# A change to a kernel

A Trainium2 kernel in raw Bass. Each change is traced through the code before it is run; then its result is given, and at the end why.

## The inputs

From the reference program:

~~~python
D_MODEL = 1024
BATCH = 1
SEQ = 512
DEPTH = 2
MEM_LEN = 256
EPS = 1e-6
ATTN_HEADS = 4
ATTN_HEAD_DIM = 64
ATTN_WIDTH = ATTN_HEADS * ATTN_HEAD_DIM
DILATED_PATTERNS = ((128, 1), (512, 4), (2048, 16))
WINDOW_BLOCK = 128
ROPE_THETA = 500000.0
ROPE_DIM = ATTN_HEAD_DIM // 4
CONV_GROUPS = 4
CONV_WIDTH = D_MODEL // 4
CONV_K = 3
GDN_HEADS = 4
GDN_HEAD_DIM = 128
GDN_WIDTH = GDN_HEADS * GDN_HEAD_DIM
GDN_CONV_K = 4
GDN_CHUNK = 64
MIX_WIDTH = ATTN_WIDTH + CONV_WIDTH + GDN_WIDTH
IN_SPLITS = (ATTN_WIDTH, ATTN_WIDTH, ATTN_WIDTH,
             CONV_WIDTH, CONV_WIDTH, CONV_WIDTH,
             GDN_WIDTH, GDN_WIDTH, GDN_WIDTH, GDN_HEADS, GDN_HEADS, GDN_WIDTH)
IN_WIDTH = 3 * ATTN_WIDTH + 3 * CONV_WIDTH + 4 * GDN_WIDTH + 2 * GDN_HEADS
XATTN_HEADS = 4
XATTN_HEAD_DIM = D_MODEL // XATTN_HEADS
XATTN_WIDTH = XATTN_HEADS * XATTN_HEAD_DIM
FFN_HIDDEN = -(-8 * D_MODEL // (3 * 256)) * 256
GRID_W = 64
CTX_LEN = 256
HEAD_DIM = 64
ROPE_THETA_2 = 10000.0
def setup_inputs(seed=0):
    out = dict(first_inputs(seed))
    for name, value in second_inputs(seed + 1).items():
        if name != "x":
            out[name + "_2"] = value
    return out
def setup_inputs(seed=0):
    import zlib
    import numpy as np
    out = dict(_drawn_inputs(seed))
    spreads = {}
    factors = {'gdn_norm': 3.819,
     'norm_xattn_pre': 2.991,
     'norm_xattn_post': 2.98,
     'norm_ffn_pre': 2.729,
     'norm_ffn_post': 3.915,
     'ctx_2': 8.0,
     'c_ctx_2': 3.63,
     'mod_b_2': 8.0,
     'norm_g_2': 8.0,
     'a_q_gain_2': 8.0,
     'a_k_gain_2': 8.0,
     'b_sink_2': 8.0,
     'c_dw_b_2': 60.599,
     'c_ln_g_2': 32.172,
     'c_ln_b_2': 64.0,
     'd_rpb_2': 169.419}
    for name, (base, spread) in spreads.items():
        noise = np.random.default_rng([zlib.crc32(name.encode()), seed]).standard_normal(out[name].shape)
        drawn = base * np.exp(spread * noise) if base else spread * noise
        out[name] = __import__('jax').numpy.asarray(drawn.astype(out[name].dtype))
    for name, factor in factors.items():
        out[name] = (out[name] * factor).astype(out[name].dtype)
    return out
~~~

## The kernel

This version passes the check below. Parts that the changes do not touch are left out, as marked.

~~~python
import itertools
from contextlib import ExitStack
import numpy as np
import concourse.bass as bass
from concourse import mybir
P = 128
D = 1024
KC = D // P
S = 512
TT = S // P
M = 256
MT = M // P
# ... lines 13 to 30 left out
QG = 2 * P
# ... lines 32 to 82 left out
def packed_weights(inputs):
    blocks = []
    for name, l, c0, n in weight_chunks():
# ... lines 86 to 88 left out
        blocks.append(w.reshape(-1, P, P))
    blocks = np.concatenate(blocks)
    tiles = blocks.reshape(-1, KC, P, P).transpose(0, 2, 1, 3)
# ... lines 92 to 248 left out
        assert key not in self.jobs, key
# ... lines 250 to 273 left out
            self.mark(("bank_filled", *key), "w_used", self.tiles)
        return self.sem("w_used"), 1
def build(nc, dram, out, book):
# ... lines 277 to 289 left out
    with ctx:
# ... lines 291 to 336 left out
        with ExitStack() as u1:
            g_qkv = sb(u1, "g_qkv", [P, 12, S])
            g_gate = sb(u1, "g_gate", [P, GH, S])
            with ExitStack() as u1a:
# ... lines 341 to 344 left out
                s_buf = sb(u1a, "s_buf", [P, 6, S])
                p_t = sb(u1a, "p_t", [P, TT, S])
# ... lines 347 to 380 left out
        with ExitStack() as u4:
            cT = sb(u4, "cT", [P, KC, M])
            with ExitStack() as u5:
# ... lines 384 to 388 left out
                with ExitStack() as u5a:
                    e_s = sb(u5a, "e_s", [P, 6, S + M])
                    e_pt = sb(u5a, "e_pt", [P, 2, 6, QG])
# ... lines 392 to 394 left out
        with ExitStack() as u7:
            d_s = sb(u7, "d_s", [P, 6, S + M])
            d_pt = sb(u7, "d_pt", [P, 2, 6, QG])
# ... lines 398 to 412 left out
        def C(name, a=0, b=None):
            at, w = cc[name]
            return con[:, at + a:at + (w if b is None else b)]
# ... lines 416 to 453 left out
        blocks = [0]
# ... lines 455 to 459 left out
        def product_steps(pe, key, inputs, kc=KC, width=P, need=None):
            outs = [claim(pe, name, *key, hold=True) for name, _, _, _ in inputs]
            for k in range(kc):
                t, b = divmod(blocks[0], KC)
# ... lines 464 to 482 left out
                blocks[0] += 1
                if k == kc - 1:
                    for name, _, _, _ in inputs:
                        book.release(name, *key)
                        book.tiles_by[(name, *key)] = blocks[0] // KC
                yield
        def group_pe(pe, jobs, need, last=True, hold=False):
            first = blocks[0] // KC
# ... lines 491 to 507 left out
            if last:
                blocks[0] += KC * len(jobs)
        def group_steps(pe, jobs, order, need, hold=False):
            first = blocks[0] // KC
            outs = [claim(pe, name, *key, hold=True) for key, (name, _, _, _) in jobs]
            waited = set()
            for k, j in order:
# ... lines 515 to 526 left out
                if k == KC - 1:
# ... lines 528 to 531 left out
                    blocks[0] += KC
                yield
        def group_tiles_pe(pe, keys, inputs, need):
            first = blocks[0] // KC
# ... lines 536 to 554 left out
            blocks[0] += KC * len(keys)
        def pre_norm_act(act, key, gain, src, hi, n, sources, before_rms=(), after=None):
# ... lines 557 to 565 left out
        def squares_act(act, key, src, n, wait=None, after=None):
# ... lines 567 to 574 left out
        def rms_act(act, key, n, scale=1.0 / D):
# ... lines 576 to 581 left out
        def sum_squares_dve(dve, key, n, after=None, count=KC):
# ... lines 583 to 605 left out
        def pre_norm_dve(dve, key, gain, src, hi, lo, n, after=None):
# ... lines 607 to 612 left out
        def post_norm_act(act, key, y, after=None, rms=True):
# ... lines 614 to 657 left out
        def split_act(act, src, c, key, n=S, hi=None):
            act.activation((a_hi if hi is None else hi)[:, c, :n], src, ACT.Copy).then_inc(*done("hi", *key, c))
        def split_dve(dve, src, c, key, n=S, hi=None, lo=None):
            dve.wait_ge(*when("hi", *key, c))
            dve.tensor_tensor((a_lo if lo is None else lo)[:, c, :n], src,
                              (a_hi if hi is None else hi)[:, c, :n].bitcast(f32), ALU.subtract)\
# ... lines 664 to 674 left out
        def att_turn_pe(pe, key, u, unit, s):
            pe.wait_ge(*when("p", *key, u))
            c = 0
            for i, (k0, nk, _, _) in enumerate(unit["parts"]):
                b = claim(pe, "pt", *key, u, i)
                for j in range(nk // P):
                    mm = pe.transpose(b[:, P * j:P * j + P], s[:, u % s.shape[1], c:c + P], ident)
                    c += P
                mm.then_inc(*filled("pt", *key, u, i))
        def att_values_pe(pe, key, units, us, terms):
            for u in us:
                for i in range(len(units[u]["parts"])):
                    pe.wait_ge(*when("pt_in", *key, u, i))
            lanes = {units[u]["lane"]: units[u]["head"] for u in us}
            spans = {}
            for u in us:
                for k0, nk, _, _ in units[u]["parts"]:
                    for kt in range(k0 // P, (k0 + nk) // P):
                        q0 = units[u]["q0"]
                        lo, hi = spans.get(kt, (q0, q0))
                        spans[kt] = (min(lo, q0), max(hi, q0 + P))
            order = sorted(spans, key=lambda kt: spans[kt][0] - spans[kt][1])
            base = units[us[0]]["q0"]
            for o in range(len(terms[0][1](0, lanes[0]))):
                b = claim(pe, "o", *key, us[-1], o)
                for n, (kt, (pt, vt)) in enumerate(itertools.product(order, terms)):
                    lo, hi = spans[kt]
                    for lane, head_no in lanes.items():
                        v = vt(kt, head_no)[o]
                        rows = v.shape[-1]
                        mm = pe.matmul(b[rows * lane:rows * lane + rows, lo - base:hi - base], v,
                                       pt(lane, kt, kt + 1, lo - base, hi - base)[:, 0, :],
                                       start=n == 0, stop=n == len(order) * len(terms) - 1, skip_group_check=True)
                mm.then_inc(*filled("o", *key, us[-1], o))
        def group_end(units, u):
            return u == len(units) - 1 or units[u + 1]["group"] != units[u]["group"]
        def group_of(units, u):
            return [v for v in range(u + 1) if units[v]["group"] == units[u]["group"]]
# ... lines 713 to 719 stand in the diff
            steps = [list(range(u, u + lanes)) for u in range(0, len(units), lanes)]
            ahead = s.shape[1] // lanes - 1
            pending = None
            for i in range(len(steps) + ahead + 1):
                if at and i in at:
                    at[i]()
                for event in (need_at or {}).get(i, ()):
# ... lines 727 to 732 stand in the diff
                if last and i >= len(steps) + ahead - 1:
                    last[i - (len(steps) + ahead - 1)]()
                turns = [i - ahead] if 0 <= i - ahead < len(steps) else []
                if turn_first and i >= len(steps):
                    if i == len(steps):
                        for step in range(i - ahead, i - ahead + turn_first):
                            for v in steps[step]:
                                att_turn_pe(pe, key, v, units[v], s)
                    if i - len(steps) < turn_first:
                        turns = []
                if pending is not None:
                    att_values_pe(pe, key, units, group_of(units, pending), terms)
                    pending = None
                for step in turns:
                    for v in steps[step]:
                        att_turn_pe(pe, key, v, units[v], s)
                if 0 <= i - ahead < len(steps) and group_end(units, steps[i - ahead][-1]):
                    pending = steps[i - ahead][-1]
            if fill:
                for _ in fill:
                    pass
        def att_col(u, i):
            return col[:, 16 + 8 * (u % 2) + i:17 + 8 * (u % 2) + i]
        def attention_dve(dve, key, units, s, before=None, between=None):
            ns = s.shape[1]
            def maxima(u):
                parts = units[u]["parts"]
                if u >= ns:
                    dve.wait_ge(*when("bank_filled", "pt", *key, u - ns, len(units[u - ns]["parts"]) - 1))
                c = 0
                for i, (k0, nk, _, mask) in enumerate(parts):
                    b = bank(dve, "s", *key, u, i)
                    m = C("zero").broadcast_to([P, nk]) if mask is None else mask
                    if i:
                        dve.wait_ge(*when("s_in", *key, u, i - 1))
                    first = units[u]["sink"] if units[u].get("sink") is not None else -3.0e38
                    dve.tensor_tensor_reduce(s[:, u % ns, c:c + nk], b[:, :nk], m, 1.0,
                                             att_col(u, i - 1) if i else first, ALU.add, ALU.max,
                                             att_col(u, i))\
                       .then_inc(*freed("s", *key, u, i, also=("s_in", *key, u, i)))
                    c += nk
                dve.wait_ge(*when("s_in", *key, u, len(parts) - 1))
                if u >= 2:
                    dve.wait_ge(*when("p", *key, u - 2))
                dve.tensor_scalar(att_col(u, 2), att_col(u, len(parts) - 1), -1.0, None, ALU.mult)\
                   .then_inc(*done("max", *key, u))
            def divide(u):
                n = sum(nk for _, nk, _, _ in units[u]["parts"])
                dve.wait_ge(*when("exp", *key, u))
                if units[u].get("sink") is not None:
                    dve.tensor_tensor(att_col(u, 3), att_col(u, 3), att_col(u, 5), ALU.add)\
                       .then_inc(*done("sum_sink", *key, u))
                    dve.wait_ge(*when("sum_sink", *key, u))
                dve.reciprocal(att_col(u, 4), att_col(u, 3)).then_inc(*done("rsum", *key, u))
                dve.wait_ge(*when("rsum", *key, u))
                dve.tensor_scalar(s[:, u % ns, :n], s[:, u % ns, :n], att_col(u, 4), None, ALU.mult)\
                   .then_inc(*done("p", *key, u))
            for u in range(len(units) + 1):
                if u < len(units):
                    if before:
                        before(u)
                    maxima(u)
                if u:
                    divide(u - 1)
                if between:
                    between(u)
        def attention_act(act, key, units, s, pt, take, between=None, behind=None, split=False):
            ns = s.shape[1]
            ahead = ns - lanes_of(units)
            pending = None
            for u in range(len(units) + ahead + 1):
                if u < len(units):
                    n = sum(nk for _, nk, _, _ in units[u]["parts"])
                    act.wait_ge(*when("max", *key, u))
                    if units[u].get("sink") is not None:
                        act.activation(att_col(u, 5), units[u]["sink"], ACT.Exp, bias=att_col(u, 2))\
                           .then_inc(*done("exp_sink", *key, u))
                    act.activation(s[:, u % ns, :n], s[:, u % ns, :n], ACT.Exp, bias=att_col(u, 2),
                                   accum_out=att_col(u, 3)).then_inc(*done("exp", *key, u))
                if between:
                    between(u)
                if pending is not None:
                    take(act, pending)
                    pending = None
                v = u - ahead
                if 0 <= v < len(units):
                    unit = units[v]
                    for i, (k0, nk, _, _) in enumerate(unit["parts"]):
                        b = bank(act, "pt", *key, v, i)
                        base = units[group_of(units, v)[0]]["q0"]
                        q0 = unit["q0"] - base
                        act.activation(pt(unit["lane"], k0 // P, (k0 + nk) // P, q0, q0 + P),
                                       b[:, :nk].rearrange("p (k q) -> p k q", q=P), ACT.Copy)\
                           .then_inc(*(done("pt_hi", *key, v, i) if split
                                       else freed("pt", *key, v, i, also=("pt_in", *key, v, i))))
                    if group_end(units, v):
                        pending = v
                if behind:
                    behind(u)
        def pair_tiles(buffer):
            return lambda lane, k0, k1, q0, q1: buffer[:, lane, k0:k1, q0:q1]
        JOBS = [job for job in in_jobs() if job[0][:2] != "gg"]
        GDN = [n for n, _, _ in JOBS if n[:2] in ("gk", "gq", "gv")]
        def g_index(name):
            return 3 * int(name[2]) + {"gq": 0, "gk": 1, "gv": 2}[name[:2]]
        def conv_index(name):
            return int(name[2]) + {"gq": 0, "gk": 4, "gv": 8}[name[:2]]
        def att_units(l):
            units = []
            for c in range(AH // 2):
                for t in range(TT):
                    for lane in range(2):
                        lo = AD * lane
                        q = a_qk[lo:lo + AD, 2 * c, P * t:P * t + P]
                        k = a_qk[lo:lo + AD, 2 * c + 1, 0:P * (t + 1)]
                        units.append({"head": 2 * c + lane, "lane": lane, "group": (c, t // 2), "q0": P * t,
                                      "parts": [(0, P * (t + 1), [(q, k)], cmask[:, P * (TT - 1 - t):S])]})
            return units
        att_pt = pair_tiles(p_t[:, :, :].rearrange("p a b -> p (a b)").rearrange("p (l k q) -> p l k q", l=2, q=QG))
        def in_product_pe(pe, l):
            together = 0
            if l:
                together = 3
                group_pe(pe, [((l,), (name, a_hi, a_lo, S)) for name, _, _ in JOBS[:together]],
                         inputs_ready(("mix", l)))
            for i, (name, _, width) in enumerate(JOBS):
                if i < together:
                    continue
                steps = product_steps(pe, (l,), [(name, a_hi, a_lo, S)], width=width,
                                      need=inputs_ready(("mix", l)) if i == 0 else None)
                if name == "ak0":
                    l2_sums = l2_sums_pe(pe, l)
                for k, _ in enumerate(steps):
                    if name in ("ak0", "av0"):
# ... lines 867 to 961 left out
        def gate_steps(pe, l):
            for h in range(GH):
                yield from product_steps(pe, (l,), [(f"gg{h}", a_hi, a_lo, S)])
        GATE_BLOCKS = [2, 3, 3, 4, 3, 3, 4, 4, 3, 3]
        def gate_unit(h):
            ended = [i for i in range(len(GATE_BLOCKS)) if sum(GATE_BLOCKS[:i + 1]) >= KC * (h + 1)][0]
# ... lines 968 to 982 left out
        def att_between_act(act, l):
            units = att_units(l)
            after = len(units) + s_buf.shape[1] - lanes_of(units)
            def between(u):
# ... lines 987 to 992 left out
            return between
# ... lines 994 to 1018 left out
        def att_between_dve(dve, l):
            short = short_conv_steps(dve, l, 1)
            def between(u):
# ... lines 1022 to 1024 left out
            return between
# ... lines 1026 to 1052 left out
        def rope_att_dve(dve, l, i):
# ... lines 1054 to 1056 left out
            dve.tensor_tensor(s_buf[:, i % 2, :], b[:, :], rope_t[:, 1, :], ALU.mult)\
# ... lines 1058 to 1062 left out
            dve.tensor_tensor(a_qk[:, i, :], a_qk[:, i, :], s_buf[:, i % 2, :], ALU.add)\
# ... lines 1064 to 1069 left out
        def att_take_act(l):
            def take(act, u):
                c, half = att_units(l)[u]["group"]
                b = bank(act, "o", "att", l, u, 0)
                act.activation(tmp[:, c, QG * half:QG * half + QG], b[:, :QG], ACT.Copy)\
                   .then_inc(*freed("o", "att", l, u, 0, also=("att_out", l, c, half)))
            return take
# ... lines 1077 to 1099 left out
        def rstd_pe(pe, key, n, hold=False):
# ... lines 1101 to 1178 left out
        MIX_GROUP = 3
        MIX_ORDER = [(k, j) for half in (range(KC // 2), range(KC // 2, KC)) for j in range(MIX_GROUP) for k in half]
        def gdn_pe(pe, l):
# ... lines 1182 to 1240 left out
            fill = group_steps(pe, [(("mix_post", l, c), ("y", a_hi, a_lo, S)) for c in range(MIX_GROUP)],
                               MIX_ORDER, inputs_ready(("out", l)), hold=True)
            for n in range(TT):
                tok = slice(P * n, P * n + P)
                st = state[:, (n - 1) % 2, :]
                if n:
# ... lines 1247 to 1252 left out
                    next(fill)
# ... lines 1254 to 1262 left out
                next(fill)
# ... lines 1264 to 1279 left out
            next(fill)
            out_sums_pe(pe, l, TT - 1)
            next(fill)
            out_row_pe(pe, l, TT - 1)
            for _ in fill:
# ... lines 1285 to 1444 left out
        def gdn_dve(dve, l):
# ... lines 1446 to 1453 left out
            def products(n):
# ... lines 1455 to 1464 left out
                op.then_inc(*done("blocks", l, n))
                dve.wait_ge(*when("blocks", l, n))
# ... lines 1467 to 1842 left out
        def even_units():
            units = []
            for x in range(2):
                for c in range(CC):
                    for t in range(TT + MT):
                        for lane in range(2):
                            h, lo = 2 * c + lane, AD * lane
                            qt = e_q[lo:lo + AD, CC * x + c, P * t:P * t + P]
                            k = e_kd[lo:lo + AD, 2 * x + h // 4, :]
                            parts = [(S, M, [(qt, k[:, CTX])], None)]
                            if t < TT:
                                a, z = (0, TT) if x == 0 else (max(0, t - 1), min(TT, t + 2))
                                mask = bmask[:, P * (a - t + 1):P * (z - t + 1)] if x else None
                                parts.insert(0, (P * a, P * (z - a), [(qt, k[:, P * a:P * z])], mask))
                            units.append({"head": QH * x + h, "lane": lane, "group": (CC * x + c, t // 2), "q0": P * t,
                                          "sink": G("sink", h) if x else None, "parts": parts})
            return units
        def even_values(kt, h):
            x, g = h // QH, (h % QH) // 4
            return [e_vt[:, kt, P * x + AD * g:P * x + AD * g + AD]]
        def even_take(units):
            def take(act, u):
                c, third = units[u]["group"]
                b = bank(act, "o", "even", u, 0)
                act.activation(e_q[:, c, QG * third:QG * third + QG], b[:, :QG], ACT.Copy)\
                   .then_inc(*freed("o", "even", u, 0, also=("e_out", c, third)))
            return take
# ... lines 1870 to 1885 left out
        def even_gate_take_act(act, u):
            c = even_gate_ended(u)
            if c is not None:
# ... lines 1889 to 1895 left out
        def even_gate_high_act(act, u):
            c = even_gate_ended(u)
            if c is not None and c < KC - 1:
# ... lines 1899 to 1904 left out
        def even_gate_split_dve(dve, u):
            c = even_gate_ended(u - 1)
            if c is not None:
# ... lines 1908 to 2018 left out
        def odd_gate_steps(pe):
            for name in ODD_GATE:
                yield from product_steps(pe, (1,), both(name)[:1])
# ... lines 2022 to 2193 left out
        def odd_units():
            units = []
            for c in range(CC):
                for t in range(TT):
                    for lane in range(2):
                        h, lo = 2 * c + lane, AD * lane
                        q = d_q[lo:lo + AD, c, P * t:P * t + P]
                        at = GW * (NROW - 1 - 2 * t)
                        units.append({"head": h, "lane": lane, "group": (c, t // 2), "q0": P * t,
                                      "parts": [(0, S, [(q, d_k[lo:lo + AD, c, LAT])], bias_of(h)[:, at:at + S]),
                                                (S, M, [(q, d_k[lo:lo + AD, c, CTX])], None)]})
            return units
# ... lines 2206 to 2218 left out
        def odd_take(act, u):
            c, half = u // (2 * TT), u // TT % 2
            b = bank(act, "o", "odd", u, 0)
            act.activation(d_q[:, c, QG * half:QG * half + QG], b[:, :QG], ACT.Copy)\
               .then_inc(*freed("o", "odd", u, 0, also=("d_out", c, half)))
            if half and c + 2 < CC:
                act.wait_ge(*when("s_in", "odd", u, 0))
# ... lines 2226 to 2239 left out
                    load_bias(act, h)
            if u == ODD_LAST:
                for c in range(2):
                    conformer_silu_act(act, c)
                    odd_silu_act(act, c)
            if u == ODD_LAST + 4:
                for c in range(1, CC):
                    odd_high_act(act, c)
                odd_silu_act(act, CC)
        def odd_out_act(act):
            for c in range(CC, KC):
                if c + 1 < KC:
                    odd_silu_act(act, c + 1)
                odd_high_act(act, c)
        def odd_out_dve(dve):
            def gated(c):
                dve.wait_ge(*(when("c_silu", c) if c < CC else when("d_out", c - CC, 1)))
                dve.wait_ge(*when("odd_gate", c))
                dve.tensor_tensor(odd_value(c), odd_value(c), odd_gate(c), ALU.mult).then_inc(*done("odd_gated", c))
            def low(c):
                split_dve(dve, odd_value(c), c, ("d_mix",), hi=b_hi, lo=b_lo)
            for c in range(2):
                gated(c)
            low(0)
            for c in range(2, CC):
                gated(c)
            for c in range(1, CC):
                low(c)
            lo_after(dve, f"{ODD_GATE[2 * CC - 1]}/lat", 1)
            for c in range(CC, KC):
                gated(c)
                if c > CC:
                    low(c - 1)
            low(KC - 1)
# ... lines 2274 to 2280 stand in the diff
            even_out_pe(pe)
            warm_pe(pe, 2, "m2", 1)
            ssq_pe(pe, ("m2", 1, "lat"), S)
            ctx_ssq_pe(pe, 1)
            warm_pe(pe, 1, "m2_rstd", 1)
            rstd_pe(pe, ("m2", 1, "lat"), S)
            ctx_rstd_pe(pe, 1)
            warm_pe(pe, 1, "odd_in")
            odd_in_pe(pe)
# ... lines 2290 to 2296 stand in the diff
                             VAR_STEPS[1] + 1: lambda: book.release("c_var")})
            group_tiles_pe(pe, [(1, 0), (1, 1)], [("d_y", b_hi, b_lo, S)], inputs_ready(("d_mix",)))
            for c in range(2, KC):
                product(pe, (1, c), [("d_y", b_hi, b_lo, S)])
            warm_pe(pe, 1, "final_sq")
            last_ssq_pe(pe, ("final",))
            warm_pe(pe, 1, "final")
            rstd_pe(pe, ("final",), S)
        def second_act(act):
            act.wait_ge(*when("bank_filled", "y", "f_post", DEPTH - 1, KC - 1))
            act.dma_start(cT[:, :, :], dram["ctxT"]).then_inc(*loaded("c_in2"))
            act.dma_start(rope_t[:, :, :], dram["axial"]).then_inc(*loaded("axial"))
            act.dma_start(bmask[:, :], dram["band_mask"]).then_inc(*loaded("bmask"))
            even_begin_act(act)
            even_in_act(act)
            attention_act(act, ("even",), even_units(), e_s, pair_tiles(e_pt), even_take(even_units()),
                          between=lambda u: (even_gate_take_act(act, u), even_tail_act(act, u)),
                          behind=lambda u: even_gate_high_act(act, u))
            even_gate_act(act)
            load_sqrt_act(act)
            odd_squares_act(act)
            rms_act(act, ("m2", 1, "lat"), S)
            ctx_rms_act(act, 1)
            hi_after(act, "e_y/lat", 0, KC - 1)
            mod_high_act(act, 1, PARTS[0])
            mod_high_act(act, 1, PARTS[1], 0, 2)
            for name, *_ in OJ[:2]:
                hi_after(act, f"{name}/lat", 1)
            mod_high_act(act, 1, PARTS[1], 2)
            odd_in_act(act)
            attention_act(act, ("odd",), odd_units(), d_s, pair_tiles(d_pt), odd_take,
                          between=lambda u: (odd_gate_take_act(act, u), conformer_between_act(act, u),
                                             odd_tail_act(act, u)),
                          behind=lambda u: odd_gate_high_act(act, u))
            odd_out_act(act)
            load_sqrt_act(act)
            for c in range(KC):
                hi_after(act, "d_y", 1, min(c, KC - 1 - SPLIT))
                act.wait_ge(*when("h3", c))
                if c >= 2:
                    act.wait_ge(*when("sq_added", "final", c - 2))
                act.activation(sq[:, c % 2, :], hT[:, c, :], ACT.Square).then_inc(*done("sq", "final", c))
            rms_act(act, ("final",), S)
            for c in range(KC):
                act.wait_ge(*when("out_ready", c))
                act.dma_start(out[:, c, :], hT[:, c, :]).then_inc(*loaded("out", c))
            act.wait_ge(*when("out", KC - 1))
        def second_dve(dve):
            even_begin_dve(dve, tmp)
            even_prep_dve(dve)
            dve.wait_ge(*when("bmask"))
            attention_dve(dve, ("even",), even_units(), e_s, between=lambda u: even_gate_split_dve(dve, u))
            even_gate_dve(dve)
            mod_gain_dve(dve, 1)
            even_out_dve(dve)
            inverse_dve(dve, ("m2", 1, "lat"), S)
            ctx_inverse_dve(dve, 1)
            lo_after(dve, "e_y/lat", 0, KC - 1)
            mod_chunks_dve(dve, 1, PARTS[0])
            mod_chunks_dve(dve, 1, PARTS[1], 0, 2)
            for name, *_ in OJ[:2]:
                lo_after(dve, f"{name}/lat", 1)
            mod_chunks_dve(dve, 1, PARTS[1], 2)
            taps = conformer_dve(dve)
            attention_dve(dve, ("odd",), odd_units(), d_s,
                          before=lambda u: bias_dve(dve, u),
                          between=lambda u: (odd_gate_split_dve(dve, u), conformer_between_dve(dve, u, taps)))
            odd_out_dve(dve)
# ... lines 2365 to 2524 left out
        def x_prob_dve(dve, l, u):
            b = bank(dve, "pt", "x", l, u, 0)
            dve.wait_ge(*when("pt_hi", "x", l, u, 0))
            tok = slice(P * (u % TT), P * (u % TT) + P)
            dve.tensor_tensor(xpt_lo[:, :, tok], b[:, :M].rearrange("p (k q) -> p k q", q=P),
                              xpt_hi[:, :, tok].bitcast(f32), ALU.subtract)\
               .then_inc(*freed("pt", "x", l, u, 0, also=("pt_in", "x", l, u, 0)))
# ... lines 2532 to 2563 left out
        def x_take_act(l):
            def take(act, u):
                h = u // TT
                for o in range(2):
                    c = 2 * h + o
                    b = bank(act, "o", "x", l, u, o)
                    if c == KC // 2:
                        act.wait_ge(*when("xq_raw", l, KC - 1))
                    act.activation(xo_hi[c], b[:, :], ACT.Copy).then_inc(*done("hi", "xo", l, c))
            return take
# ... lines 2574 to 2581 left out
        def ffn_pe(pe, l):
            group_pe(pe, [((l, j), (name, a_hi, a_lo, S)) for name, j in FFN_FIRST], inputs_ready(("f", l)))
            for j in range(1, FC):
                if j > 1:
                    steps = product_steps(pe, (l, j), [("gate_p", a_hi, a_lo, S)])
                    for k, _ in enumerate(steps):
# ... lines 2588 to 2622 left out
        def ffn_act(act, l):
# ... lines 2624 to 2627 left out
            def split(j):
                act.wait_ge(*when("hidden", l, j))
                split_act(act, tmp[:, 4 * (j % 2) + 3, :], j, ("hid", l), hi=f_hi)
            for j in range(FC):
# ... lines 2632 to 2634 left out
                split(j)
# ... lines 2636 to 2707 left out
        def rope_table_dve(dve):
            two_pi = 2 * np.pi
            part1 = 6.28125
            part2 = two_pi - part1
            magic = 1.5 * 2.0 ** 23
            ang, n, r = acc[:, 0, :], acc[:, 1, :], pad[:, 0, 0:S]
            def step(op, i):
                op.then_inc(*done("rope_step", i))
                dve.wait_ge(*when("rope_step", i))
            dve.wait_ge(*when("pos"))
            step(dve.tensor_copy(r, pos[:, :]), "f")
            step(dve.tensor_scalar(ang, r, C("inv_freq"), None, ALU.mult), "ang")
            for w, quarter in ((0, 0.25), (1, 0.0)):
                step(dve.tensor_scalar(n, ang, 1 / two_pi, quarter, ALU.mult, ALU.add), (w, 0))
                step(dve.tensor_scalar(n, n, magic, None, ALU.add), (w, 1))
                step(dve.tensor_scalar(n, n, magic, None, ALU.subtract), (w, 2))
                step(dve.scalar_tensor_tensor(out=r, in0=n, scalar=-part1, in1=ang, op0=ALU.mult, op1=ALU.add), (w, 3))
                step(dve.scalar_tensor_tensor(out=r, in0=n, scalar=-part2, in1=r, op0=ALU.mult, op1=ALU.add), (w, 4))
                step(dve.tensor_scalar(r, r, two_pi * quarter, 3.1415925, ALU.add, ALU.min), (w, 5))
                dve.tensor_scalar(rope_t[:, w, :], r, -3.1415925, None, ALU.max).then_inc(*done("angle", w))
                dve.wait_ge(*when("angle", w))
        def rope_table_act(act):
            for w in range(2):
                act.wait_ge(*when("angle", w))
                act.activation(rope_t[:, w, :], rope_t[:, w, :], ACT.Sin).then_inc(*done("rope_table", w))
            act.wait_ge(*when("rope_table", 1))
        def h_before(l):
            return (lambda c: (f"h_in{c}",)) if l == 0 else (lambda c: ("h", "f_post", l - 1, c))
        block = ctx.enter_context(nc.Block())
        layers = range(DEPTH)
        @block.tensor
        def _(pe):
            for l in layers:
                in_product_pe(pe, l)
# ... lines 2742 to 2748 stand in the diff
                    product(pe, ("mix_post", l, c), [("y", a_hi, a_lo, S)])
                    if c == 4:
                        ssq_pe(pe, ("mem", l), M)
                    if c == 5:
                        rstd_pe(pe, ("mem", l), M)
                        book.go_on_at("ssq", "mem", l)
                    if c == 6:
                        for first in reversed(range(MIX_GROUP)):
                            book.release("y", "mix_post", l, first)
                        book.go_on_at("y", "mix_post", l, 0)
                memory_product_pe(pe, l)
                x_product_pe(pe, l)
                attention_pe(pe, ("x", l), x_units(l), x_s,
                             [(x_tiles(xpt_hi), x_values(xvt_hi)), (x_tiles(xpt_lo), x_values(xvt_hi)),
                              (x_tiles(xpt_hi), x_values(xvt_lo))],
                             need=[("xk_in", l, 1), ("xvt_in", l, 3), ("xq_in", l, 1)],
                             need_at={TT: [("xq_in", l, 3)], 2 * TT: [("xq_in", l, 5)], 3 * TT: [("xq_in", l, 7)]},
                             fill=x_steps(pe, l), blocks=x_blocks)
                for c in range(X_POST, KC):
                    product(pe, ("x_post", l, c), [("y", xo_hi, xo_lo, S)])
                last_ssq_pe(pe, ("x_post", l))
                warm_pe(pe, 1, "x_rstd", l)
                rstd_pe(pe, ("x_post", l), S)
                warm_pe(pe, 2, "f", l)
                ffn_pe(pe, l)
                last_ssq_pe(pe, ("f_post", l))
                warm_pe(pe, 1, "f_rstd", l)
                rstd_pe(pe, ("f_post", l), S)
                warm_pe(pe, 2, "mix", l + 1)
            second_pe(pe)
        @block.sync
        def _(sp):
            sp.dma_start(par[:, :], dram["params"]).then_inc(*loaded("params"))
            load_weights(sp)
        @block.scalar
        def _(act):
            for c in range(KC):
                act.dma_start(hT[:, c, :], dram["xT"][:, c, :]).then_inc(*loaded(f"h_in{c}"))
            act.dma_start(pos[:, :], dram["positions"].broadcast_to([P, S])).then_inc(*loaded("pos"))
            act.wait_ge(*when("col_zero"))
            act.activation(col[:, 14:15], col[:, 14:15], ACT.Copy)
            act.wait_ge(*when("params"))
            for l in layers:
                for c in range(KC):
                    high_act(act, ("mix", l), f"mix_pre{l}", hT, a_hi, S, h_before(l), c)
                    if l == 0 and c == 0:
                        split_hi(act, 1)
                split_hi(act, SPLIT)
                if l == 0:
                    act.wait_ge(*when("consts"))
                squares_act(act, ("mix", l), lambda c: hT[:, c, :], S,
                            after=(lambda c: group_after_act(act, [(name, l) for name, _, _ in JOBS[:3]], c)) if l else None)
                for name, _, _ in JOBS[:2]:
                    hi_after(act, name, l)
                rms_act(act, ("mix", l), S)
                hi_after(act, JOBS[3 if l else 2][0], l)
                rstd_act(act, ("mix", l), S)
                if l == 0:
                    rope_table_act(act)
                in_product_act(act, l)
                attention_act(act, ("att", l), att_units(l), s_buf, att_pt, att_take_act(l),
                              between=att_between_act(act, l))
                gdn_act(act, l)
                memory_act(act, l)
                memory_norm_act(act, l)
                memory_product_act(act, l)
                attention_act(act, ("x", l), x_units(l), x_s, x_tiles(xpt_hi), x_take_act(l),
                              between=lambda u: x_between_act(act, l, u),
                              behind=lambda u: x_behind_act(act, l, u), split=True)
                hi_after(act, "y", "x_post", l, 0)
                post_norm_act(act, ("x_post", l), y_x, after=lambda c: hi_after(act, "y", "x_post", l, c))
                pre_norm_act(act, ("f", l), f"f_pre{l}", hT, a_hi, S, lambda c: ("h", "x_post", l, c),
                             after=lambda c: group_after_act(act, [(name, l, j) for name, j in FFN_FIRST], c))
                hi_after(act, "up_p", l, 1)
                rstd_act(act, ("f", l), S)
                ffn_act(act, l)
                down_act(act, l)
            second_act(act)
        @block.vector
        def _(dve):
            dve.memset(col[:, 14:15], 0.0).then_inc(*done("col_zero"))
            dve.wait_ge(*when("params"))
            for c in range(KC):
                low_dve(dve, ("mix", 0), "mix_pre0", hT, a_hi, a_lo, S, c)
                if c == 0:
                    split_lo(dve, 1)
            split_lo(dve, SPLIT)
            dve.wait_ge(*when("consts"))
            sum_squares_dve(dve, ("mix", 0), S)
            for l in layers:
                for name, _, _ in JOBS[:2]:
                    lo_after(dve, name, l)
                if l == 0:
                    rope_table_dve(dve)
                inverse_dve(dve, ("mix", l), S)
                lo_after(dve, JOBS[3 if l else 2][0], l)
                in_product_dve(dve, l)
                dve.wait_ge(*when("cmask", l))
                attention_dve(dve, ("att", l), att_units(l), s_buf, between=att_between_dve(dve, l))
                for u in range(len(att_units(l)) + 1, 2 * len(GATE_BLOCKS) + 1):
# ... lines 2849 to 2854 left out
                attention_dve(dve, ("x", l), x_units(l), x_s,
                              before=lambda u: u >= X_PROB_LAG and x_prob_dve(dve, l, u - X_PROB_LAG),
                              between=lambda u: x_between_dve(dve, l, u))
# ... lines 2858 to 2914 left out
~~~

## The check

Each version is built for the chip and then run in the instruction-level simulator with its race detector on. The run must end, and the outputs must be finite and agree with the reference within bounds. A version can fail by a data race, a semaphore race, a deadlock, NaN or inf, wrong values, a read of memory that it has not written, or a refusal by the build. The simulator fills memory that was never written with NaN and refuses most reads of bytes that still belong to an earlier tile.

## Change 1, to the kernel above

~~~diff
--- before.py
+++ after.py
@@ -713,7 +713,7 @@
         def lanes_of(units):
             return 1 + max(unit["lane"] for unit in units)
         def attention_pe(pe, key, units, s, terms, need=(), fill=None, blocks=None, need_at=None, last=None, at=None,
-                         turn_first=0):
+                         turn_first=0, values_first=False):
             for event in need:
                 pe.wait_ge(*when(*event))
             lanes = lanes_of(units)
@@ -727,6 +727,9 @@
                     pe.wait_ge(*when(*event))
                 if i < len(steps):
                     att_scores_pe(pe, key, steps[i], units)
+                if values_first and pending is not None and i < len(steps):
+                    att_values_pe(pe, key, units, group_of(units, pending), terms)
+                    pending = None
                 if fill:
                     for _ in range(blocks(i)):
                         next(fill, None)
@@ -2274,7 +2277,7 @@
         def second_pe(pe):
             ctx_rstd_pe(pe, 0)
             even_in_pe(pe)
-            attention_pe(pe, ("even",), even_units(), e_s, [(pair_tiles(e_pt), even_values)], turn_first=2,
+            attention_pe(pe, ("even",), even_units(), e_s, [(pair_tiles(e_pt), even_values)], turn_first=2, values_first=True,
                          need=[("e_roped", f"aq{CC - 1}"), ("e_kd", 0, 1, 1), ("e_vt_in", "bv", 1)],
                          need_at={CC * (TT + MT): [("e_roped", SWAPS[-1]), ("e_kd", 1, 1, 1)]},
                          fill=even_gate_steps(pe), blocks=even_gate_blocks)
@@ -2290,7 +2293,7 @@
             attention_pe(pe, ("odd",), odd_units(), d_s,
                          [(pair_tiles(d_pt), lambda kt, h: [d_vt[:, kt, AD * h:AD * h + AD]])],
                          need=[("d_vt_in", 5), ("dq", CC - 1), ("dk", CC - 1, "ctx")],
-                         fill=odd_gate_steps(pe), blocks=lambda i: 4, turn_first=1,
+                         fill=odd_gate_steps(pe), blocks=lambda i: 4, turn_first=1, values_first=True,
                          at={MEAN_STEP: lambda: conformer_mean_pe(pe),
                              VAR_STEPS[0]: lambda: conformer_var_pe(pe, 0),
                              VAR_STEPS[1]: lambda: conformer_var_pe(pe, 2),
@@ -2742,7 +2745,7 @@
                 attention_pe(pe, ("att", l), att_units(l), s_buf,
                              [(att_pt, lambda kt, h: [a_vt[:, kt, AD * h:AD * h + AD]])],
                              need=[("roped", l, i) for i in range(4)] + [("avt_in", l, 1)],
-                             fill=gate_steps(pe, l), blocks=lambda i: (GATE_BLOCKS + [0])[min(i, len(GATE_BLOCKS))],
+                             values_first=True, fill=gate_steps(pe, l), blocks=lambda i: (GATE_BLOCKS + [0])[min(i, len(GATE_BLOCKS))],
                              last=(lambda: gdn_rows_pe(pe, l, 0), lambda: (gdn_rows_pe(pe, l, 1), gdn_grams_pe(pe, l, 0))))
                 gdn_pe(pe, l)
                 for c in range(MIX_GROUP, KC):
~~~

### Trace

1. Hunks in diff order.
   - `attention_pe` gains `values_first=False`.
   - A new block follows `att_scores_pe`. When set and `i < len(steps)`, it issues the pending `att_values_pe` before `fill` and clears `pending`. It touches the "o" bank claim, the "pt_in" waits and the pt buffer.
   - The "even" call sets the flag (`e_s`, `e_pt`, `even_gate_steps`).
   - The "odd" call sets it (`d_s`, `d_pt`, `odd_gate_steps`).
   - The "att" call sets it (`s_buf`, `p_t`, `gate_steps`).

2. Are values ever issued twice or lost? `s_buf`, `e_s` and `d_s` have 6 slots and lanes is 2, so `ahead = 6 // 2 - 1 = 2`. At i = 0, 1, 2 `pending` is None, because a turn starts at i = 2 (step 0) and step 0 ends no group. At i = 3 step 1 is turned, its group ends and `pending` becomes 1's last unit, 3. At i = 4 the new block issues values for units 0 to 3 and clears `pending`, so the old call is skipped. For "att", `len(steps)` is 8: values fall at 4, 6 (new place) and 8, 10 (old place). Each group is issued once.

3. Can the earlier wait on "pt_in" close a cycle? At PE step i the values need units up to 2i-5, turned at i-1. ACT copies unit v at `u = v + 4`, at most 2i-1. The exp of 2i-1 needs max of 2i-1, whose scores were issued at i-1. `maxima(2i-1)` waits for "bank_filled" of "pt" 2i-7, a unit of step i-4 turned at i-2. With i = 4: unit 3 is copied at u = 7, after exp 7 from scores step 3; `maxima(7)` waits for pt of unit 1, turned at i = 2. All lie before the moved values in PE order.

4. Could ACT's `between` at u ≤ 2i-1 wait for a gate product finished by the fill of step i, which now comes later? In "att", `GATE_BLOCKS` sums to 2, 5, 8, 12, 15, 18, 22, 26, 29, 32, so products end in fills 2, 5, 7 and 9. At i = 4 nothing ends, and at i = 6 nothing ends; moving values over those fills passes no completion. That closes "att" for gate waits. For "odd", 4 blocks per step end a product at fills 1, 3, 5, ..., while values fall at even i, again with no completion crossed. For "even", `even_gate_blocks` and `even_gate_ended` are left out, so this is not settled in print; a trap needs ACT to take a product before the scores of its own step.

5. Does the claim order of banks create a circular wait? In "att", products start at blocks 1, 9, 17, 25: fills 0, 3, 5, 7. None starts in fills 4 or 6, so the claim sequence is unchanged. In "odd", a product starts at each even i, so "o" is now claimed before the gate bank. An "o" bank last holding scores of step i is freed by `maxima(2i)` and `maxima(2i+1)`. The latter waits for pt 2i-5 (turned at i-1) and p 2i-1, from an exp ACT reaches at u = 2i-1. One last holding pt is copied by u = 2i-1. An older "o" was taken at an earlier u. None needs the current values. The allocator itself is left out.

6. Is the pt buffer overwritten while values read it? ACT's `take(act, pending)` calls `bank(act, "o", ...)`, ahead of the next group's copies in the same iteration. For unit 3, take is at u = 8 and unit 4's copy follows. Take uses the filled event of the values' last matmul; the Trainium skill (TensorE page) says matmuls complete in program order, so an earlier matmul is also finished.

7. Does take write earlier over something still read? `even_take` and `odd_take` overwrite the query columns of their own group. The scores that read them precede the values on PE, and take waits for the values. `att_take_act` writes `tmp`; its other users in that span are unprinted, though the removed intermediary is only gate matmuls on `a_hi`/`a_lo`.

8. Do `at`, `need_at` and weight counts shift? `at` and `need_at` run before scores, as previously. Values never advance `blocks[0]`, so weight tile order stands. `turn_first` and `last` act at i ≥ 8 in "att", outside the new condition; "even" and "odd" turn early only at `i == len(steps)`.

9. Forecast: no printed fault. Numbers are the same sums in the same order. The riskiest access is the earlier "pt_in" wait together with the "o" claim; it closes with `att_turn_pe` having run at i-1 and `take(act, pending)` preceding the next copies. The residue is the unseen even gate schedule and allocator.

Verdict before the run: it passes the check (chance of passing: 83 in 100).

### Result

The version passed the check. It also gave the right result on a Trainium2 chip.

## Why change 1 passed

A near version failed with a data race:

~~~text
RaceCondition: Single-core race (core 0)
READ(p_t) without proper synchronization with prior op WRITE(p_t) which is Activation instruction #106, but this READ is only synchronized with Activation instructions through #104.
Prior Instruction I-16055 : ACT Activation wait:S[bank_filled]>=26 out=[dt.float32@p_t_set:[[2048, 128], [256, 3], [1, 128]]] in=[dt.float32@bank4_set:[[512, 128], [1, 384]], 0, 1, 0] func=ActivationFunctionType.Copy  update:S[bank_free4]++1
[cut]
~~~

From that version to this one (the hunks that bear on the fault; 7 others are left out):

~~~diff
--- before.py
+++ after.py
@@ -741,5 +744,5 @@
                     if i - len(steps) < turn_first:
                         turns = []
-                if pending is not None and not (late and turns):
+                if pending is not None:
                     att_values_pe(pe, key, units, group_of(units, pending), terms)
                     pending = None
@@ -747,7 +750,4 @@
                     for v in steps[step]:
                         att_turn_pe(pe, key, v, units[v], s)
-                if pending is not None:
-                    att_values_pe(pe, key, units, group_of(units, pending), terms)
-                    pending = None
                 if 0 <= i - ahead < len(steps) and group_end(units, steps[i - ahead][-1]):
                     pending = steps[i - ahead][-1]
@@ -815,6 +815,4 @@
                 if between:
                     between(u)
-                if pending is not None and late and u < len(units) + ahead:
-                    later, pending = pending, None
                 if pending is not None:
                     take(act, pending)
@@ -833,7 +831,4 @@
                     if group_end(units, v):
                         pending = v
-                if later is not None and v >= later + lanes_of(units):
-                    take(act, later)
-                    later = None
                 if behind:
                     behind(u)
@@ -2751,5 +2746,5 @@
                              [(att_pt, lambda kt, h: [a_vt[:, kt, AD * h:AD * h + AD]])],
                              need=[("roped", l, i) for i in range(4)] + [("avt_in", l, 1)],
-                             late=True, fill=gate_steps(pe, l), blocks=lambda i: (GATE_BLOCKS + [0])[min(i, len(GATE_BLOCKS))],
+                             values_first=True, fill=gate_steps(pe, l), blocks=lambda i: (GATE_BLOCKS + [0])[min(i, len(GATE_BLOCKS))],
                              last=(lambda: gdn_rows_pe(pe, l, 0), lambda: (gdn_rows_pe(pe, l, 1), gdn_grams_pe(pe, l, 0))))
                 gdn_pe(pe, l)
@@ -2815,5 +2810,5 @@
                     rope_table_act(act)
                 in_product_act(act, l)
-                attention_act(act, ("att", l), att_units(l), s_buf, att_pt, att_take_act(l), late=True,
+                attention_act(act, ("att", l), att_units(l), s_buf, att_pt, att_take_act(l),
                               between=att_between_act(act, l))
                 gdn_act(act, l)
~~~

The easiest place to break is `p_t`. `att_pt` holds one group only: 2 lanes × 4 key tiles × 256 queries = 2048 columns, so unit 4 (t = 2, q0 minus base 0) writes the columns unit 0 used. The protection is in `attention_act`: `take(act, pending)` stands before the copies of the same trip. At u = 8 ACT first takes group (0, 0) from the "o" bank, filled by the last value matmul, and only then copies unit 4. Change 1 leaves this alone. It issues the value matmuls before `fill`, which moves the reads earlier on PE.

The near version broke exactly that. Its `later, pending = pending, None` put the take off until `v >= later + lanes_of(units)`, so units 4 and 5 were copied before it. Its PE, through `not (late and turns)`, turned them before issuing the values. The write in the message covers `[256, 3]` by 128 from 384 bank columns: three key tiles, a t = 2 unit. It is likely unit 4 or 5, read by the values of units 0 to 3, whose "pt_in" waits reach only #104. The message gives the rule: a read must be ordered with the prior write to its bytes. The code shows the intended order, values before overwrite.

The trace in hindsight. The forecast was right. Step 6 decided it: take at u = 8, then unit 4's copy, the order whose loss the near run reports.

One step is false in part. Step 8: "`turn_first` and `last` act at i ≥ 8 in "att"". "att" passes no `turn_first`, and `last` starts at `len(steps) + ahead - 1` = 8 + 2 - 1 = 9. The conclusion stands, since 9 is outside `i < len(steps)`.

The counts in steps 2 to 5 recompute correctly: values at 4, 6, 8, 10; gate ends at fills 2, 5, 7, 9; pt 2i-5 turned at i-1.

Step 4 left the even gate schedule open, step 5 the allocator, step 7 other users of `tmp`; these lines are not printed. The passing run settles them for this version.

To carry over. When value matmuls are moved against transposes in a pipelined attention whose probability buffer holds one group, check that the ACT queue still waits for those matmuls (here through the output take) before it copies the next group's tiles into the buffer.
